# Plain DMA traffic of the projection, attention and routing phases moved from the GpSimd queue to the Sync queue, with the K/V spills and the pad-row zeroing issued later

A Trainium2 kernel in Tile, reviewed for correctness before it was run.

## The reference

~~~python
import jax, jax.numpy as jnp
from jax import lax
import numpy as np
D_MODEL = 1024
BATCH = 1
SEQ = 1024
DEPTH = 1
D_CONV = D_MODEL // 2
D_POOL = D_MODEL // 2
D_SC = D_MODEL // 2
CONV_A_K = 31
SC_K = 3
POOL_WINDOWS = (2, 4, 8, 16)
N_POOL_GROUPS = len(POOL_WINDOWS)
POOL_GROUP_DIM = D_POOL // N_POOL_GROUPS
POOL_OUT_DIM = D_MODEL // N_POOL_GROUPS
MAX_WINDOW = max(POOL_WINDOWS)
N_BRANCH = 3
PROJ_SPLITS = (D_CONV, 2 * D_CONV, 2 * D_CONV + D_POOL, 2 * D_CONV + D_POOL + D_SC,
               2 * D_CONV + D_POOL + 2 * D_SC, 2 * D_CONV + D_POOL + 3 * D_SC)
D_IN_PROJ = 2 * D_CONV + D_POOL + 3 * D_SC + N_BRANCH * D_MODEL
N_MEM = 256
XATTN_HEADS = 4
XATTN_HEAD_DIM = D_MODEL // XATTN_HEADS
MOE_GROUPS = 4
EXPERTS_PER_GROUP = 4
N_EXPERTS = MOE_GROUPS * EXPERTS_PER_GROUP
EXPERT_TOP_K = 2
D_EXPERT = D_MODEL // 4
EPS = 1e-6
kernel_name = "hybrid_gated_conv_pool_shortconv_hiermoe"
def rmsnorm(x, g):
    xf = x.astype(jnp.float32)
    y = xf * lax.rsqrt(jnp.mean(xf * xf, axis=-1, keepdims=True) + EPS)
    return (y * g.astype(jnp.float32)).astype(x.dtype)
def layernorm(x, g, b):
    xf = x.astype(jnp.float32)
    mu = jnp.mean(xf, axis=-1, keepdims=True)
    var = jnp.mean(jnp.square(xf - mu), axis=-1, keepdims=True)
    y = (xf - mu) * lax.rsqrt(var + EPS)
    return (y * g.astype(jnp.float32) + b.astype(jnp.float32)).astype(x.dtype)
def causal_dwconv(u, w):
    k = w.shape[0]
    u_pad = jnp.pad(u, ((0, 0), (k - 1, 0), (0, 0)))
    return lax.conv_general_dilated(
        u_pad, w[:, None, :].astype(u.dtype), window_strides=(1,), padding='VALID',
        dimension_numbers=('NWC', 'WIO', 'NWC'), feature_group_count=u.shape[-1])
def multiscale_pool_minus_token(u):
    s = u.shape[1]
    uf = u.astype(jnp.float32)
    cs = jnp.cumsum(uf, axis=1)
    cs_pad = jnp.pad(cs, ((0, 0), (MAX_WINDOW, 0), (0, 0)))
    t = jnp.arange(s, dtype=jnp.int32)
    outs = []
    for i, w in enumerate(POOL_WINDOWS):
        c0, c1 = i * POOL_GROUP_DIM, (i + 1) * POOL_GROUP_DIM
        prev = cs_pad[:, MAX_WINDOW - w:MAX_WINDOW - w + s, c0:c1]
        cnt = jnp.minimum(t + 1, w).astype(jnp.float32)[None, :, None]
        outs.append((cs[:, :, c0:c1] - prev) / cnt - uf[:, :, c0:c1])
    return jnp.concatenate(outs, axis=-1).astype(u.dtype)
def gated_branch_mixer(h, w_in, conv_a_w, conv_a_b, ln_a_g, ln_a_b, w_a_out,
                       w_pool_grp, pool_scale, conv_c_w, w_c_out, w_o):
    bsz, s, _ = h.shape
    proj = h @ w_in
    a_val, a_gate, u_pool, c_x, c_b, c_c, g = jnp.split(proj, PROJ_SPLITS, axis=-1)
    a = a_val * jax.nn.sigmoid(a_gate)
    a = causal_dwconv(a, conv_a_w) + conv_a_b
    a = jax.nn.silu(layernorm(a, ln_a_g, ln_a_b)) @ w_a_out
    p = multiscale_pool_minus_token(u_pool).reshape(bsz, s, N_POOL_GROUPS, POOL_GROUP_DIM)
    p = jnp.einsum('bsgc,gco->bsgo', p, w_pool_grp).reshape(bsz, s, D_MODEL) * pool_scale
    c = (c_b * causal_dwconv(c_c * c_x, conv_c_w)) @ w_c_out
    gates = jax.nn.sigmoid(g).reshape(bsz, s, N_BRANCH, D_MODEL)
    merged = gates[:, :, 0] * a + gates[:, :, 1] * p + gates[:, :, 2] * c
    return merged @ w_o
def memory_cross_attention(h, mem_n, w_xq, w_xkv, w_xo):
    bsz, s, _ = h.shape
    q = (h @ w_xq).reshape(bsz, s, XATTN_HEADS, XATTN_HEAD_DIM)
    k, v = jnp.split(mem_n @ w_xkv, 2, axis=-1)
    k = k.reshape(bsz, N_MEM, XATTN_HEADS, XATTN_HEAD_DIM)
    v = v.reshape(bsz, N_MEM, XATTN_HEADS, XATTN_HEAD_DIM)
    scores = jnp.einsum('bshd,bmhd->bhsm', q, k).astype(jnp.float32) * (XATTN_HEAD_DIM ** -0.5)
    probs = jax.nn.softmax(scores, axis=-1).astype(v.dtype)
    o = jnp.einsum('bhsm,bmhd->bshd', probs, v).reshape(bsz, s, D_MODEL)
    return o @ w_xo
def hierarchical_moe(h, w_rg, b_rg, w_re, b_re, w_e_gate, w_e_up, w_e_down):
    bsz, s, d = h.shape
    t = h.reshape(-1, d)
    n = t.shape[0]
    p_grp = jax.nn.softmax((t @ w_rg + b_rg).astype(jnp.float32), axis=-1)
    g_val, g_idx = lax.top_k(p_grp, 1)
    le = (t @ w_re + b_re).astype(jnp.float32).reshape(n, MOE_GROUPS, EXPERTS_PER_GROUP)
    le_sel = jnp.take_along_axis(le, g_idx[:, :, None], axis=1)[:, 0]
    p_exp = jax.nn.softmax(le_sel, axis=-1)
    e_val, e_idx = lax.top_k(p_exp, EXPERT_TOP_K)
    e_val = e_val / jnp.sum(e_val, axis=-1, keepdims=True)
    weight = g_val * e_val
    eid = g_idx * EXPERTS_PER_GROUP + e_idx
    gate = jnp.sum(jax.nn.one_hot(eid, N_EXPERTS, dtype=jnp.float32) * weight[..., None], axis=1)
    act = jax.nn.silu(jnp.einsum('nd,edf->nef', t, w_e_gate)) * jnp.einsum('nd,edf->nef', t, w_e_up)
    act = act * gate[:, :, None].astype(act.dtype)
    out = jnp.einsum('nef,efd->nd', act, w_e_down)
    return out.reshape(bsz, s, d)
def setup_inputs(seed: int = 0) -> dict:
    key = jax.random.key(seed)
    ks = jax.random.split(key, 32)
    f32 = jnp.float32
    def nrm(k, shape, scale):
        return jax.random.normal(k, shape, f32) * scale
    def gain(k, shape):
        return 1.0 + 0.02 * jax.random.normal(k, shape, f32)
    L = DEPTH
    return {
        "x": nrm(ks[0], (BATCH, SEQ, D_MODEL), 1.0),
        "mem": nrm(ks[1], (BATCH, N_MEM, D_MODEL), 1.0),
        "norm_mix_g": gain(ks[2], (L, D_MODEL)),
        "w_in": nrm(ks[3], (L, D_MODEL, D_IN_PROJ), D_MODEL ** -0.5),
        "conv_a_w": nrm(ks[4], (L, CONV_A_K, D_CONV), CONV_A_K ** -0.5),
        "conv_a_b": nrm(ks[5], (L, D_CONV), 0.02),
        "ln_a_g": gain(ks[6], (L, D_CONV)),
        "ln_a_b": nrm(ks[7], (L, D_CONV), 0.02),
        "w_a_out": nrm(ks[8], (L, D_CONV, D_MODEL), D_CONV ** -0.5),
        "w_pool_grp": nrm(ks[9], (L, N_POOL_GROUPS, POOL_GROUP_DIM, POOL_OUT_DIM), POOL_GROUP_DIM ** -0.5),
        "pool_scale": gain(ks[10], (L, D_MODEL)),
        "conv_c_w": nrm(ks[11], (L, SC_K, D_SC), SC_K ** -0.5),
        "w_c_out": nrm(ks[12], (L, D_SC, D_MODEL), D_SC ** -0.5),
        "w_o": nrm(ks[13], (L, D_MODEL, D_MODEL), D_MODEL ** -0.5),
        "norm_x_g": gain(ks[14], (L, D_MODEL)),
        "norm_mem_g": gain(ks[15], (L, D_MODEL)),
        "w_xq": nrm(ks[16], (L, D_MODEL, D_MODEL), D_MODEL ** -0.5),
        "w_xkv": nrm(ks[17], (L, D_MODEL, 2 * D_MODEL), D_MODEL ** -0.5),
        "w_xo": nrm(ks[18], (L, D_MODEL, D_MODEL), D_MODEL ** -0.5),
        "norm_ffn_g": gain(ks[19], (L, D_MODEL)),
        "w_rg": nrm(ks[20], (L, D_MODEL, MOE_GROUPS), D_MODEL ** -0.5),
        "b_rg": nrm(ks[21], (L, MOE_GROUPS), 0.01),
        "w_re": nrm(ks[22], (L, D_MODEL, N_EXPERTS), D_MODEL ** -0.5),
        "b_re": nrm(ks[23], (L, N_EXPERTS), 0.01),
        "w_e_gate": nrm(ks[24], (L, N_EXPERTS, D_MODEL, D_EXPERT), D_MODEL ** -0.5),
        "w_e_up": nrm(ks[25], (L, N_EXPERTS, D_MODEL, D_EXPERT), D_MODEL ** -0.5),
        "w_e_down": nrm(ks[26], (L, N_EXPERTS, D_EXPERT, D_MODEL), D_EXPERT ** -0.5),
        "norm_f_g": gain(ks[27], (D_MODEL,)),
    }
def reference(x, mem, norm_mix_g, w_in, conv_a_w, conv_a_b, ln_a_g, ln_a_b, w_a_out,
              w_pool_grp, pool_scale, conv_c_w, w_c_out, w_o, norm_x_g, norm_mem_g,
              w_xq, w_xkv, w_xo, norm_ffn_g, w_rg, b_rg, w_re, b_re,
              w_e_gate, w_e_up, w_e_down, norm_f_g):
    for l in range(DEPTH):
        h = rmsnorm(x, norm_mix_g[l])
        x = x + gated_branch_mixer(h, w_in[l], conv_a_w[l], conv_a_b[l], ln_a_g[l], ln_a_b[l],
                                   w_a_out[l], w_pool_grp[l], pool_scale[l], conv_c_w[l],
                                   w_c_out[l], w_o[l])
        x = x + memory_cross_attention(rmsnorm(x, norm_x_g[l]), rmsnorm(mem, norm_mem_g[l]),
                                       w_xq[l], w_xkv[l], w_xo[l])
        x = x + hierarchical_moe(rmsnorm(x, norm_ffn_g[l]), w_rg[l], b_rg[l], w_re[l], b_re[l],
                                 w_e_gate[l], w_e_up[l], w_e_down[l])
    return rmsnorm(x, norm_f_g)
_drawn_inputs = setup_inputs
def setup_inputs(seed=0):
    import zlib
    import numpy as np
    out = dict(_drawn_inputs(seed))
    spreads = {}
    factors = {'conv_a_b': 2.671,
     'ln_a_g': 3.425,
     'ln_a_b': 3.757,
     'pool_scale': 4.154,
     'norm_x_g': 5.939,
     'norm_mem_g': 4.805,
     'b_rg': 64.0,
     'b_re': 64.0,
     'norm_f_g': 9.689,
     'norm_ffn_g': 8.0}
    for name, (base, spread) in spreads.items():
        noise = np.random.default_rng([zlib.crc32(name.encode()), seed]).standard_normal(out[name].shape)
        drawn = base * np.exp(spread * noise) if base else spread * noise
        out[name] = __import__('jax').numpy.asarray(drawn.astype(out[name].dtype))
    for name, factor in factors.items():
        out[name] = (out[name] * factor).astype(out[name].dtype)
    return out
~~~

## The kernel before

This version passed the check below.

Parts that the change does not touch are left out, as marked.

~~~python
from contextlib import ExitStack
import concourse.bass as bass
import concourse.tile as tile
from concourse import mybir
from concourse.bass import ds
from concourse.masks import make_identity
from concourse._compat import with_exitstack
F32 = mybir.dt.float32
F32R = mybir.dt.float32r
BF16 = mybir.dt.bfloat16
I32 = mybir.dt.int32
AF = mybir.ActivationFunctionType
OP = mybir.AluOpType
AX = mybir.AxisListType
PSUM = bass.MemoryType.PSUM
DRAM = bass.MemoryType.DRAM
P = 128
D = 1024
S = 1024
KD = D // P
NT = S // P
NMEM = 256
NH = 4
NE = 16
TAPS = 31
PADA = TAPS - 1
PADP = 16
EPS = 1e-6
BIG = 1e30
NBLK = S // P
ORDER = [0, 4, 8, 12, 1, 5, 9, 13, 2, 6, 10, 14, 3, 7, 11, 15]
NF = 14
NB_MORE = NF * (NBLK - 2) + (NE - NF) * NBLK
CW = {}
# ... lines 35 to 39 left out
NCOL = _off
# ... lines 41 to 53 left out
class Stream:
# ... lines 55 to 66 left out
    def load_to(self, n):
        n = min(n, len(self.items))
        while self.n_dma < n:
            i = self.n_dma
            src = self.items[i][0]
            r = self.raws_of(i)
            if isinstance(r, tuple):
                pool, tag, nb = r
                r = pool.tile([P, D], F32, tag=tag, bufs=nb, name=f"raw{i}")
            r = r[:, :src.shape[1]]
            self.queue.dma_start(r, src)
            self.raw[i] = r
            self.n_dma += 1
    def split_to(self, n):
# ... lines 81 to 83 left out
        while self.n_split < n:
            i = self.n_split
            pool, th, tl, nb = self.rings_of(i)
            hi = pool.tile([P, D], F32R, tag=th, bufs=nb, name=f"wh{i}")
            lo = pool.tile([P, D], F32R, tag=tl, bufs=nb, name=f"wl{i}")
            raw = self.raw.pop(i)
            w = raw.shape[1]
            hi = hi[:, :w]
# ... lines 92 to 109 left out
def kernel_body(ctx: ExitStack, tc: tile.TileContext, x, mem, rows, cols, w_in, w_ac,
                             w_pool, w_o, w_q, w_kv, w_xo, w_r, b_r, w_e, out):
    nc = tc.nc
    ctx.enter_context(tc.manual_schedule())
    pe, act, dve, pool_e = nc.tensor, nc.scalar, nc.vector, nc.gpsimd
    dram = ctx.enter_context(tc.tile_pool(name="dram", bufs=1, space=DRAM))
    kv_d = dram.tile([4, P, D], F32, name="kv_d")
    x1_d = dram.tile([S, D], F32, name="x1_d")
    t_d = dram.tile([S + P, D], F32, name="t_d")
    x2_d = dram.tile([S + P, D], F32, name="x2_d")
    blk_d = dram.tile([NB_MORE * P + P, 2], I32, name="blk_d")
    row_d = dram.tile([NB_MORE * P, 6], I32, name="row_d")
    const = ctx.enter_context(tc.tile_pool(name="const", bufs=1))
    psums = ctx.enter_context(ExitStack())
    acc = psums.enter_context(tc.tile_pool(name="acc", bufs=3, space=PSUM))
    sm = psums.enter_context(tc.tile_pool(name="sm", bufs=2, space=PSUM))
    small = ctx.enter_context(tc.tile_pool(name="small", bufs=2))
    def acc_tile(name):
        t = acc.tile([P, D], F32, tag="acc", name=name)
# ... lines 129 to 131 left out
    ident = const.tile([P, P], F32, name="ident")
    colt = const.tile([P, NCOL + 1], F32, name="colt")
    onesm = const.tile([P, P], F32, name="onesm")
# ... lines 135 to 138 left out
    def rstd_of(ss, name, n=1, unit=None, y=None, base=EPS):
        unit = unit or dve
        pool = small if y is None else mo
        v = pool.tile([P, NT], F32, tag="v", bufs=2, name=f"v_{name}")[:, :n]
        q = pool.tile([P, NT], F32, tag="q", bufs=2, name=f"q_{name}")[:, :n]
        if y is None:
            y = pool.tile([P, NT], F32, tag="y", bufs=2, name=f"y_{name}")[:, :n]
# ... lines 146 to 160 left out
    def sumsq(src, junk, name):
        ss = small.tile([P, 1], F32, tag="ss", name=f"ss_{name}")
        act.activation(junk, src, AF.Square, accum_out=ss)
        return ss
    def transposes(src, name, n=8):
        ps = acc_tile(f"tr_{name}")
        for k in range(n):
            pe.transpose(ps[:, k * P:(k + 1) * P], src[:, k * P:(k + 1) * P], ident)
        return ps
    def split_into(dst, src):
        act.copy(dst.hi, src)
        dve.tensor_tensor(dst.lo, src, dst.hi.bitcast(F32), op=OP.subtract)
    def chan_of(j):
        return merged[:, :, j * P:(j + 1) * P]
# ... lines 175 to 177 left out
    hpool = mix.enter_context(tc.tile_pool(name="hpool", bufs=1, reuse_waits="tile"))
    hT = Split(hpool.tile([P, KD, S], F32R, name="hTh"), hpool.tile([P, KD, S], F32R, name="hTl"))
    wpool = mix.enter_context(tc.tile_pool(name="wpool", bufs=3, reuse_waits="tile"))
    pre = ExitStack()
    pp = pre.enter_context(tc.tile_pool(name="pp", bufs=1, reuse_waits="tile"))
    memT = Split(pp.tile([P, KD, NMEM], F32R, name="memTh"), pp.tile([P, KD, NMEM], F32R, name="memTl"))
    g_mix = pp.tile([P, D], F32, name="g_mix")
    xr = {}
    def load_rows(key, src, queue):
        t = pp.tile([P, D], F32, tag="xr", bufs=5, name=f"xr_{key}")
        xr[key] = t
        queue.dma_start(t, src)
    def x_load(i):
        load_rows(i, x[i * P:(i + 1) * P, :], nc.sync)
    load_rows("m0", mem[0:P, :], nc.sync)
    nc.sync.dma_start(colt[:, 0:NCOL], cols)
    load_rows("m1", mem[P:2 * P, :], nc.sync)
    items = [(w_kv[i], None) for i in range(16)]
    st = Stream(nc, wpool, "raw", [(wpool, "wh", "wl", 3), (pp, "w2h", "w2l", 2)], items, nc.sync)
    st.raws_of = lambda i: (pp, "raw2", 1) if i % 4 == 3 else (wpool, "raw", 3)
    st.units_of = lambda i: (act, pool_e if i in (0, 7, 9, 11, 13, 15) else dve)
# ... lines 199 to 206 left out
    junk = pp.tile([P, D], F32, name="junk")
# ... lines 208 to 210 left out
    def prep_square(key, b, i, n):
        if i == 0:
            sums[b] = small.tile([P, n], F32, tag="ssb", name=f"ssb{b}")
# ... lines 214 to 216 left out
    def prep_scale(key, b, i, g):
        xn = pp.tile([P, D], F32, tag="xn", bufs=2, name=f"xn_{key}")
        dve.scalar_tensor_tensor(xn, xr[key], rstds[b][:, i:i + 1], g, op0=OP.mult, op1=OP.mult)
        xn_of[key] = xn
    def prep_tr(key):
        xn_of[key] = transposes(xn_of[key], key)
    def prep_ev(key, dst):
        split_into(dst, k8(xn_of.pop(key)))
    mps = [acc_tile(f"tr_m{h}") for h in range(2)]
    for i in range(2):
# ... lines 227 to 229 left out
    for h in range(2):
        src = {4 * h + k: mps[h][:, k * NMEM:(k + 1) * NMEM] for k in range(4)}
        for k in src:
            act.activation(memT.hi[:, k, :], src[k], AF.Copy, scale=col("gm", k))
        if h == 0:
            st.split_to(1)
        for k in src:
            dve.scalar_tensor_tensor(memT.lo[:, k, :], src[k], col("gm", k), memT.hi[:, k, :].bitcast(F32),
                                     op0=OP.mult, op1=OP.subtract)
    st.split_to(3)
# ... lines 240 to 243 left out
    st.load_to(7)
    nc.sync.dma_start(g_mix, rows[0:1, :].to_broadcast([P, D]))
    prep_rstd("m", 2)
    rbm = pp.tile([P, NMEM], F32, name="rbm")
    diag = pp.tile([P, 2, P], F32, name="diag")
    for i in range(2):
        dve.tensor_scalar(diag[:, i, :], ident, rstds["m"][:, i:i + 1], None, op0=OP.mult)
    def mem_scale():
        ps = sm.tile([P, 512], F32, tag="sm", name="rbm_ps")
# ... lines 253 to 270 left out
    def xstep():
        for f in xplan.pop(xat[0], []):
            f()
        xat[0] += 1
    mst_items = []
    W_ITEM = {}
# ... lines 277 to 281 left out
    T_AV, T_AG, T_U, T_CX, T_CB, T_CC, T_GA, T_GP, T_GC = 0, 4, 8, 12, 16, 20, 24, 32, 40
# ... lines 283 to 288 left out
            add_in(T_U + q)
            add_in(T_GP + 2 * q)
            add_in(T_GP + 2 * q + 1)
            add_item(("pool", q), w_pool[q])
    for i in range(4):
        add_in(T_CX + i)
        add_in(T_CC + i)
        add_in(T_CB + i)
    for br, tg in ((1, T_GC), (0, T_GA)):
        for j in range(8):
            add_in(tg + j)
            if j % 2 == 0:
                add_item(("out", br, j // 2), w_ac[br, j // 2])
    mst = Stream(nc, wpool, "raw", [(wpool, "wh", "wl", 3)], mst_items, nc.sync)
    for c in range(16):
        st.load_to(c + 5)
        st.split_to(c + 3)
        if c % 4 == 0:
            ps = acc_tile(f"kv{c}")
        w = st.get(c)
        o = ps[:, (c % 4) * NMEM:(c % 4 + 1) * NMEM]
        if c == 0:
            for k in range(KD):
                pe.matmul(o, lhsT=w.hi[:, k * P:(k + 1) * P], rhs=memT.hi[:, k, :], start=k == 0, stop=False)
                pe.matmul(o, lhsT=w.hi[:, k * P:(k + 1) * P], rhs=memT.lo[:, k, :], start=False, stop=False)
            for k in range(KD):
                pe.matmul(o, lhsT=w.lo[:, k * P:(k + 1) * P], rhs=memT.hi[:, k, :], start=False, stop=k == KD - 1)
        else:
            for k in range(KD):
                mm3(nc, [o], w[:, k * P:(k + 1) * P], [memT[:, k, :]], k == 0, k == KD - 1)
        if c == 3:
            mem_scale()
        if c == 13:
            mst.load_to(2)
        if c == 15:
            mst.split_to(1)
        xstep()
        if c % 4 == 3:
            ev = pp.tile([P, D], F32, tag="ev", bufs=2, name=f"kvev{c}")
            dve.tensor_tensor(ev.rearrange("p (c m) -> p c m", c=4), ps.rearrange("p (c m) -> p c m", c=4),
                              rbm[:, None, :].to_broadcast([P, 4, NMEM]), op=OP.mult)
            pool_e.dma_start(kv_d[c // 4], ev)
    while xplan:
        xstep()
    mst.split_to(2)
    pre.close()
    mg_pool = ctx.enter_context(tc.tile_pool(name="mg", bufs=1, side="right", reuse_waits="tile"))
    merged = mg_pool.tile([P, NT, D], F32, name="merged")
    apool = ExitStack()
    ap_ = apool.enter_context(tc.tile_pool(name="convp", bufs=1, side="right", reuse_waits="tile"))
    mp = mix.enter_context(tc.tile_pool(name="mp", bufs=1, reuse_waits="tile"))
    def tmp_tile(name, w=D):
        t = mp.tile([P, D + PADP], F32, tag="tmp", bufs=4, name=name)
        return t[:, :w]
    zeros = merged[:, 7, :]
    pool_e.memset(zeros, 0.0)
    for dst in (t_d, x2_d, out):
        pool_e.dma_start(dst[S:S + P, :], zeros)
    fillers = []
    def fill(n):
        for _ in range(n):
            if fillers:
                fillers.pop(0)()
    conv = [ap_.tile([P, S], F32, name=f"conv{i}") for i in range(4)]
    def queue_conv(i, glu):
        def tap0():
            dve.tensor_scalar(conv[i], glu[:, 0:S], col("conv_w", i * TAPS), col("conv_b", i),
                              op0=OP.mult, op1=OP.add)
        fillers.append(tap0)
        for k in range(1, TAPS):
            fillers.append(lambda k=k: dve.scalar_tensor_tensor(
                conv[i], glu[:, k:k + S], col("conv_w", i * TAPS + k), conv[i], op0=OP.mult, op1=OP.add))
    steps = []
    def proj(key, ev, nfill):
        def mm():
            w = mst.get(W_ITEM[key])
# ... lines 365 to 374 left out
            return ps
        steps.append((W_ITEM[key], mm, ev, nfill))
    sig = {}
    def ev_sig(key):
# ... lines 379 to 383 left out
    def stage_a(i):
        proj(("in", T_AG + i), ev_sig(("a", i)), 5)
        def ev(ps):
            glu = ap_.tile([P, PADA + S], F32, tag="glu", bufs=2, name=f"glu{i}")
            pool_e.memset(glu[:, 0:PADA], 0.0)
            dve.tensor_tensor(glu[:, PADA:PADA + S], ps, sig.pop(("a", i)), op=OP.mult)
            queue_conv(i, glu)
        proj(("in", T_AV + i), ev, 5)
    def stage_p(g):
        w = 2 << g
        bh = mp.tile([P, S], F32R, tag="bh", bufs=4, name=f"ph{g}")
        bl = mp.tile([P, S], F32R, tag="bl", bufs=4, name=f"pl{g}")
# ... lines 396 to 418 left out
        for q in range(2):
            j = 2 * g + q
            def mm(j=j, q=q):
# ... lines 422 to 424 left out
                return ps
            def ev(ps, j=j):
                dve.scalar_tensor_tensor(chan_of(j), k8(ps), col("pool_s", j), k8(sig.pop(("p", j))),
                                         op0=OP.mult, op1=OP.mult)
            steps.append((W_ITEM[("pool", g)], mm, ev, 0))
    cbr = []
    def stage_c1(i):
# ... lines 432 to 445 left out
        def ev_b(ps):
            c = loc["c"]
            dve.tensor_tensor(c, ps, c, op=OP.mult)
            b = Split(mp.tile([P, S], F32R, tag="bh", bufs=4, name=f"cbh{i}"),
                      mp.tile([P, S], F32R, tag="bl", bufs=4, name=f"cbl{i}"))
# ... lines 451 to 455 left out
    def stage_out(br, tg, j, bvec):
# ... lines 457 to 464 left out
        def mm_halves():
            w = mst.get(W_ITEM[("out", br, j // 2)])
            pss = []
            for c0 in (0, 512):
                ps = sm.tile([P, 512], F32, tag="sm", name=f"pso{br}_{j}_{c0}")
# ... lines 470 to 474 left out
        def ev_halves(pss):
            s = k8(sig.pop((br, j)))
            for h, ps in enumerate(pss):
                sh = s[:, 4 * h:4 * h + 4, :]
# ... lines 479 to 481 left out
        if tg == T_GA and j == 7:
            steps.append((W_ITEM[("out", br, j // 2)], mm_halves, ev_halves, 0))
            return
        def ev(ps):
            s = sig.pop((br, j))
            dve.tensor_tensor(s, ps, s, op=OP.mult)
            dve.tensor_tensor(chan_of(j), chan_of(j), k8(s), op=OP.add)
        steps.append((W_ITEM[("out", br, j // 2)], mm, ev, 1))
    sbr = []
    def ln_queue():
        loc = {}
        def sum4(dst, srcs):
            dve.tensor_tensor(dst, srcs[0], srcs[1], op=OP.add)
            return [lambda s=s: dve.tensor_tensor(dst, dst, s, op=OP.add) for s in srcs[2:]]
        def f_sum():
            loc["t"] = tmp_tile("lnsum")
# ... lines 498 to 500 left out
        def f_red(h, name):
            ps = sm.tile([P, 512], F32, tag="sm", name=f"{name}{h}")
# ... lines 503 to 567 left out
    def split_s():
        fill(len(fillers))
        for i in range(4):
            b = Split(mp.tile([P, S], F32R, tag="bh", bufs=4, name=f"sh{i}"),
                      mp.tile([P, S], F32R, tag="bl", bufs=4, name=f"sl{i}"))
            split_into(b, conv[i])
            sbr.append(b)
    a_items = [(w_o[k], None) for k in range(KD)] + [(kv_d[k], None) for k in range(2)] \
        + [(w_q[k], None) for k in range(KD)] + [(kv_d[2 + k], None) for k in range(2)] \
        + [(w_xo[k], None) for k in range(KD)] + [(w_e[e, q], None) for e in range(NE) for q in range(6)]
    for n, (wi, mm, ev, nf) in enumerate(steps):
        if n == ln_at:
            fill(len(fillers))
            ln_queue()
        if n == s_at:
            split_s()
            apool.close()
            w0p = ctx.enter_context(tc.tile_pool(name="w0p", bufs=1, side="right", reuse_waits="tile"))
            ast = Stream(nc, wpool, "raw", [(w0p, "wh3", "wl3", 3)], a_items, nc.sync)
        if n in (s_at + 6, s_at + 9, s_at + 12):
            ast.split_to((n - s_at) // 3 - 1)
        ahead = max(s[0] for s in steps[:n + 3])
        mst.load_to(ahead + 2)
        mst.split_to(ahead + 1)
        ps = mm()
        fill(nf)
        ev(ps)
    mix.close()
    rp = ctx.enter_context(tc.tile_pool(name="rp", bufs=1, reuse_waits="tile"))
    att = ExitStack()
    xpool = att.enter_context(tc.tile_pool(name="xpool", bufs=1, reuse_waits="tile"))
    sml = att.enter_context(tc.tile_pool(name="sml", bufs=2, reuse_waits="tile"))
    atp = att.enter_context(tc.tile_pool(name="atp", bufs=1, reuse_waits="tile"))
    pool_e.memset(atp.tile([P, 64], F32, name="shift"), 0.0)
    ringp = ctx.enter_context(tc.tile_pool(name="ringp", bufs=1, side="right", reuse_waits="tile"))
    NB = 9
    ring_a = (w0p, "wh3", "wl3", 3)
    ring_b = (ringp, "wh9", "wl9", NB)
    I_KT, I_WQ, I_VT, I_XO, EW = 8, 10, 18, 20, 28
# ... lines 607 to 631 left out
    def ring_tile(i, name):
        pool, th, tl, nb = ring_a if i < 3 else ring_b
        return Split(pool.tile([P, D], F32R, tag=th, bufs=nb, name=f"{name}h{i}"),
                     pool.tile([P, D], F32R, tag=tl, bufs=nb, name=f"{name}l{i}"))
    grow = xpool.tile([P, D], F32, name="grow")
    w_rt = xpool.tile([P, KD, 20], F32, name="w_rt")
    b_rt = xpool.tile([P, 20], F32, name="b_rt")
    iota256 = xpool.tile([P, 256], F32, name="iota256")
    desc = xpool.tile([P, NE], F32, name="desc")
    trif = xpool.tile([P, P], F32, name="trif")
    tri = xpool.tile([P, P], BF16, name="tri")
    tokp = rp.tile([P, 2, NT], F32, name="tokp")
    tokr = rp.tile([P, 2, NT, 3], F32, name="tokr")
    ones = rp.tile([P, P], BF16, name="ones")
    oneh = xpool.tile([P, 2, NT, 2 * P], BF16, name="oneh")
    w12 = rp.tile([P, 2, NT], F32, name="w12")
    lg = rp.tile([P, NT, 20], F32, name="lg")
    s1 = rp.tile([P, NT, NE], F32, name="s1")
    s2 = rp.tile([P, NT, NE], F32, name="s2")
    gs = rp.tile([P, NT, 4], F32, name="gs")
    gm = rp.tile([P, NT], F32, name="gm")
    m1 = rp.tile([P, NT], F32, name="m1")
    m2 = rp.tile([P, NT], F32, name="m2")
    r12 = rp.tile([P, 2, NT], F32, name="r12")
    msum = rp.tile([P, NE], BF16, name="msum")
    idxf = rp.tile([P, 2, NE], F32, name="idxf")
    toki = rp.tile([P, 2, NE], I32, name="toki")
    wslot = rp.tile([P, 2, NE], F32, name="wslot")
    cnti = rp.tile([P, NE + 4], I32, name="cnti")
    cntf = rp.tile([P, NE + 4], F32, name="cntf")
    res = {}
    def res_load(g, src):
        t = atp.tile([P, D], F32, tag="res", bufs=3, name=f"res{g}")
        pool_e.dma_start(t, src[(g % NT) * P:(g % NT + 1) * P, :])
        res[g] = t
    def routing_loads():
        pool_e.dma_start(grow, rows[1:2, :].to_broadcast([P, D]))
        pool_e.dma_start(w_rt, w_r)
        pool_e.dma_start(b_rt, b_r.to_broadcast([P, 20]))
        small_int = dict(allow_small_or_imprecise_dtypes=True)
        pool_e.iota(iota256, pattern=[[1, 256]], base=0, channel_multiplier=0, **small_int)
        pool_e.iota(desc, pattern=[[-1, NE]], base=NE, channel_multiplier=0, **small_int)
        pool_e.iota(tokp[:, 0, :], pattern=[[0, NT]], base=0, channel_multiplier=1, **small_int)
        pool_e.iota(tokp[:, 1, :], pattern=[[P, NT]], base=0, channel_multiplier=0, **small_int)
        pool_e.iota(idxf, pattern=[[0, 2], [0, NE]], base=S, channel_multiplier=1, **small_int)
        for k in range(2):
            pool_e.iota(tokr[:, k, :, 1:3], pattern=[[P, NT], [P, 2]], base=-S, channel_multiplier=0, **small_int)
        pool_e.iota(trif, pattern=[[1, P]], base=0, channel_multiplier=-1, **small_int)
    def routing_consts():
        for k in range(KD):
            dve.tensor_scalar(w_rt[:, k, :], w_rt[:, k, :], col("gf", k), None, op0=OP.mult)
        dve.tensor_scalar(tri, trif, 0.0, None, op0=OP.is_gt)
        dve.memset(ones, 1.0)
        dve.memset(msum, 0.0)
    def row_tile(name):
        t = atp.tile([P, D], F32, tag="xn", bufs=3, name=name)
        return t
    def act_split(name):
        return Split(atp.tile([P, KD, P], F32R, tag="ah", bufs=2, name=f"ah{name}"),
                     atp.tile([P, KD, P], F32R, tag="al", bufs=2, name=f"al{name}"))
    def slot(t):
        return k8(merged[:, t, :])
    live = {}
    def post_norm(ps, g, dst, key):
        r = res[g]
        dve.tensor_tensor(r, ps, r, op=OP.add)
        t = g % NT
        pool_e.dma_start(dst[t * P:(t + 1) * P, :], r)
        xn = row_tile(f"xn{key}{t}")
        return r, xn, sumsq(r, xn, f"{key}{t}")
    def w_norm(t):
        x1, xn, ss = live.pop(("x1", t))
        dve.tensor_scalar(xn, x1, rstd_of(ss, f"w{t}"), None, op0=OP.mult)
        live["w", t] = xn
    def post_w(ps, t):
        live["x1", t] = post_norm(ps, t, x1_d, "w")
    def tr_back(key, t):
        ps = transposes(live.pop((key, t)), f"{key}{t}")
        act.copy(slot(t), k8(ps))
    def post_s(ps, t):
        sc = 1.0 / 16.0
        mx = sml.tile([P, NH], F32, tag="mx", name=f"mx{t}")
        sums = sml.tile([P, NH], F32, tag="sums", name=f"sums{t}")
# ... lines 715 to 722 left out
    def s_norm(t):
        pr, sums = live.pop(("e", t))
        dve.reciprocal(sums, sums)
        for h in range(NH):
            sl = slice(h * NMEM, (h + 1) * NMEM)
            dve.tensor_scalar(pr[:, sl], pr[:, sl], sums[:, h:h + 1], None, op0=OP.mult)
        live["s", t] = pr
    def post_v(ps, t):
        x2, xn, ss = post_norm(ps, 16 + t, x2_d, "v")
        r = rstd_of(ss, f"v{t}")
        live["v", t] = r
        live["x2", t] = x2, xn, r
    def v_norm(t):
        x2, xn, r = live.pop(("x2", t))
        dve.scalar_tensor_tensor(xn, x2, r, grow, op0=OP.mult, op1=OP.mult)
        pool_e.dma_start(t_d[t * P:(t + 1) * P, :], xn)
    def first_max(vals, n, sel, mx, name):
        q = sml.tile([P, NE], F32, tag="fm", name=f"fm_{name}")
        qm = sml.tile([P, 1], F32, tag="fmm", name=f"fmm_{name}")
        dve.tensor_reduce(mx, vals, axis=AX.X, op=OP.max)
        dve.scalar_tensor_tensor(q[:, :n], vals, mx, desc[:, :n], op0=OP.is_equal, op1=OP.mult)
        dve.tensor_reduce(qm, q[:, :n], axis=AX.X, op=OP.max)
        dve.tensor_scalar(sel, q[:, :n], qm, None, op0=OP.is_equal)
    def v_tr(t):
        ps = transposes(res[16 + t], f"v{t}")
        tT = row_tile(f"tT{t}")
        act.copy(tT, ps)
        live["vt", t] = tT
    def logits(pr, tT, ks):
        for k in ks:
            pe.matmul(pr[:, 0:20], lhsT=tT[:, k * P:(k + 1) * P], rhs=w_rt[:, k, :], start=k == 0, stop=k == KD - 1)
    def v_logits(t):
        pr = sm.tile([P, 512], F32, tag="sm", name=f"rt{t}")
        logits(pr, live.pop(("vt", t)), range(KD))
        v_choice(t, pr)
    def v_choice(t, pr):
        dve.scalar_tensor_tensor(lg[:, t, :], pr[:, 0:20], live.pop(("v", t)), b_rt, op0=OP.mult, op1=OP.add)
        gsel = sml.tile([P, 4], F32, tag="gsel", name=f"gsel{t}")
        first_max(lg[:, t, 0:4], 4, gs[:, t, :], gm[:, t:t + 1], f"g{t}")
        dve.tensor_scalar(gsel, gs[:, t, :], -1.0, BIG, op0=OP.add, op1=OP.mult)
        ml = sml.tile([P, 4, 4], F32, tag="ml", name=f"ml{t}")
        dve.tensor_tensor(ml, lg[:, t, 4:20].rearrange("p (g e) -> p g e", g=4),
                          gsel[:, :, None].to_broadcast([P, 4, 4]), op=OP.add)
        mlf = ml.rearrange("p g e -> p (g e)")
        first_max(mlf, NE, s1[:, t, :], m1[:, t:t + 1], f"a{t}")
        dve.scalar_tensor_tensor(mlf, s1[:, t, :], -2.0 * BIG, mlf, op0=OP.mult, op1=OP.add)
        first_max(mlf, NE, s2[:, t, :], m2[:, t:t + 1], f"b{t}")
        both = sml.tile([P, NE], BF16, tag="both", name=f"both{t}")
        dve.tensor_tensor(both, s1[:, t, :], s2[:, t, :], op=OP.add)
        live["both", t] = both
    def v_rank(t):
        both = live.pop(("both", t))
        prk = sm.tile([P, 512], F32, tag="sm", name=f"rk{t}")
        pe.matmul(prk[:, 0:NE], lhsT=ones, rhs=msum, start=True, stop=False)
        pe.matmul(prk[:, 0:NE], lhsT=tri, rhs=both, start=False, stop=True)
        dve.tensor_tensor(msum, msum, both, op=OP.add)
        junk = sml.tile([P, NE], F32, tag="junk", name=f"junk{t}")
# ... lines 780 to 787 left out
        for k, s in ((0, s1), (1, s2)):
            si.append(sml.tile([P, 3, NE], BF16, tag=f"si{k}", name=f"si{k}_{t}"))
            dve.tensor_tensor(si[k], s[:, t:t + 1, :].to_broadcast([P, 3, NE]),
                              tokr[:, k, t, :, None].to_broadcast([P, 3, NE]), op=OP.mult)
        live["tok", t] = si
    def v_slots(t):
        si = live.pop(("tok", t))
        pi = sm.tile([P, 512], F32, tag="sm", name=f"pi{t}")
        for b in range(2):
# ... lines 797 to 800 left out
        flat = idxf.rearrange("p b e -> p (b e)")
        dst = toki.rearrange("p b e -> p (b e)") if t == NT - 1 else flat
        dve.tensor_tensor(dst, flat, pi[:, 0:2 * NE], op=OP.add)
    def act_split_of(t, parts=1):
        a = act_split(f"t{t}")
# ... lines 806 to 897 left out
    mid = {}
    T7 = NT - 1
    for t in range(T7):
        for key, f in (((t + 1, 1), v_tr), ((t + 1, 3), v_logits), ((t + 1, 6), v_norm), ((t + 2, 0), v_rank), ((t + 2, 5), v_slots)):
            mid.setdefault(key, []).append(lambda t=t, f=f: f(t))
    for t in range(T7):
        ps = gemm("v", t, wv, mid)
        if t < 6:
# ... lines 906 to 912 left out
    a = state["a"]
    x2 = res[16 + T7]
    xn = row_tile("xnv7")
    xgr, tT7 = merged[:, 7, :], merged[:, 6, :]
    ss = small.tile([P, 1], F32, tag="ss", name="ss_v7a")
    ss2 = small.tile([P, 1], F32, tag="ss", name="ss_v7b")
# ... lines 919 to 922 left out
    def add_half(h):
        dve.tensor_tensor(x2[:, cols(h)], ph[h], x2[:, cols(h)], op=OP.add)
        act.activation(xn[:, cols(h)], x2[:, cols(h)], AF.Square, accum_out=(ss, ss2)[h])
        pool_e.tensor_tensor(xgr[:, cols(h)], x2[:, cols(h)], grow[:, cols(h)], op=OP.mult)
    def tr_half(h):
        if not h:
            seven["tr"] = acc_tile("tr_v7")
        for k in range(4 * h, 4 * h + 4):
            pe.transpose(seven["tr"][:, k * P:(k + 1) * P], x2[:, k * P:(k + 1) * P], ident)
        act.copy(tT7[:, cols(h)], seven["tr"][:, cols(h)])
    steps = {0: [lambda: v_rank(5)], 2: [lambda: v_tr(6)], 5: [lambda: v_logits(6)], 8: [lambda: add_half(0)],
             9: [lambda: v_slots(5)], 11: [lambda: v_rank(6), lambda: v_norm(6)], 13: [lambda: tr_half(0)]}
    for h in range(2):
        for k in range(KD):
            mm3(nc, [ph[h]], a[:, k, :], [wv[k][:, cols(h)]], k == 0, k == KD - 1)
            for f in steps.get(8 * h + k, []):
                f()
    ast.load_to(EW + 2 * T7)
    add_half(1)
    pool_e.dma_start(x2_d[T7 * P:, :][0:P, :], x2)
    dve.tensor_scalar(ss, ss, 1.0 / D, EPS, op0=OP.mult, op1=OP.add)
    rstd7 = rstd_of(ss2, "v7", base=ss)
    rt7 = sm.tile([P, 512], F32, tag="sm", name="rt7")
    logits(rt7, tT7, range(4))
    tr_half(1)
    v_slots(6)
    act.activation(xn, xgr, AF.Copy, scale=rstd7)
    act.dma_start(t_d[T7 * P:S, :], xn)
    logits(rt7, tT7, range(4, 8))
    live["v", T7] = rstd7
    v_choice(T7, rt7)
    v_rank(7)
    v_slots(7)
    ET = mybir.EngineType
    CALC = [ET.PE, ET.Activation, ET.DVE]
    CALC_P = CALC + [ET.Pool]
    pc = sm.tile([P, 512], F32, tag="sm", name="pc")
    pe.matmul(pc[:, 0:NE], lhsT=ones, rhs=msum, start=True, stop=True)
    SLOTS = {"x": (3, 4, 5, 6, 7), "y": (0, 1, 2), "f": (0, 1, 2, 5)}
# ... lines 962 to 973 left out
    def by_rows(e, b, move):
# ... lines 975 to 980 left out
        with cmp.Else():
            move(P // 2, idx[0:P // 2])
    def gather_rows(dst, src, e, b):
        by_rows(e, b, lambda n, idx: pool_e.indirect_dma_start(
            out=dst[0:n], out_offset=None, in_=src[:, :], in_offset=bass.IndirectOffsetOnAxis(ap=idx, axis=0)))
    def add_rows(ys, idx):
        pool_e.indirect_dma_start(out=x2_d[:, :], out_offset=bass.IndirectOffsetOnAxis(ap=idx, axis=0),
                                  in_=ys, in_offset=None, compute_op=OP.add)
    def gather(e, b):
        xg[e, b] = mslot("x")
        gather_rows(xg[e, b], t_d, e, b)
    gather(0, 0)
    dve.tensor_copy(cntf[:, 0:NE], pc[:, 0:NE])
# ... lines 994 to 1003 left out
    ast.split_to(EW + 6)
    def x_tr(src, ps):
        for k in range(KD):
            pe.transpose(ps[k // 4][:, k % 4 * P:(k % 4 + 1) * P], src[:, k * P:(k + 1) * P], ident)
    def x_split(ps, dst):
        for h in range(2):
            split_into(dst[h], ps[h].rearrange("p (k c) -> p k c", k=4))
    def x_in(src, ps, dst):
        x_tr(src, ps)
        x_split(ps, dst)
    def gate_up(xs, w, ps):
        for h in range(2):
# ... lines 1016 to 1021 left out
    wfull = xpool.tile([P, 2, NT, NE], F32, name="wfull")
    wpart = xpool.tile([P, 2, NT, 3, NE], BF16, name="wpart")
    gv = xpool.tile([P, NT], F32, name="gv")
    e4 = xpool.tile([P, NT, 4], F32, name="e4")
    dve.tensor_tensor(e4, lg[:, :, 0:4], gm[:, :, None].to_broadcast([P, NT, 4]), op=OP.subtract)
    act.activation(e4, e4, AF.Exp)
    dve.tensor_tensor(m2, m2, m1, op=OP.subtract)
# ... lines 1029 to 1035 left out
    for k, s in ((0, s1), (1, s2)):
        dve.tensor_tensor(wfull[:, k], s, w12[:, k, :, None].to_broadcast([P, NT, NE]), op=OP.mult)
    for c in range(3):
        dve.tensor_copy(wpart[:, :, :, c, :], wfull)
# ... lines 1040 to 1044 left out
    warm = sm.tile([P, 512], F32, tag="sm", name="warm")
# ... lines 1046 to 1048 left out
    pw = sm.tile([P, 512], F32, tag="sm", name="pw")
# ... lines 1050 to 1065 left out
    mo = ctx.enter_context(tc.tile_pool(name="mo", bufs=1, reuse_waits="tile"))
    def xs_tile(name):
        return [Split(mo.tile([P, 4, P], F32R, tag=f"xh{h}", bufs=2, name=f"xh{h}_{name}"),
                      mo.tile([P, 4, P], F32R, tag=f"xl{h}", bufs=2, name=f"xl{h}_{name}")) for h in range(2)]
    def act_of(ps, name):
        sg = mo.tile([P, 256], F32, tag="sg", bufs=2, name=f"sg{name}")
# ... lines 1072 to 1086 left out
    xs0 = next_in(0, [sm.tile([P, 512], F32, tag="sm", name=f"xe1_{h}") for h in range(2)])
    psums.close()
    bank = ctx.enter_context(tc.tile_pool(name="bank", bufs=1, space=PSUM))
    def bank_tile(name, tag="bank"):
        t = bank.tile([P, 512], F32, tag=tag, bufs={"bank": 4, "at": 2, "y": 2}[tag], name=name)
# ... lines 1092 to 1094 left out
    def act_tiles(name):
        return (bank_tile(f"at{name}", "at"),
                Split(mo.tile([P, 2 * P], F32R, tag="aTh", bufs=3, name=f"aTh{name}"),
                      mo.tile([P, 2 * P], F32R, tag="aTl", bufs=3, name=f"aTl{name}")))
# ... lines 1099 to 1115 left out
    grow2 = mo.tile([P, D], F32, name="grow2")
    fjunk = mo.tile([P, D], BF16, name="fjunk")
    pa, aT = act_tiles("0")
    nsum = mo.tile([P, NT], F32, name="nsum")
    nrstd = mo.tile([P, NT], F32, name="nrstd")
    fsum = mo.tile([P, NE - NF, 2, 2], F32, name="fsum")
    frstd = mo.tile([P, NE - NF, 2], F32, name="frstd")
    N_ITEMS = EW + 6 * NE
    nat, fin = {}, {}
    def norm_load(t):
        pool, tag, nb = raw_of_ring(N_ITEMS + t)
        nat[t] = pool.tile([P, D], F32, tag=tag, bufs=nb, name=f"nat{t}")
        nc.sync.dma_start(nat[t], x2_d[t * P:(t + 1) * P, :])
    def norm_squares(*ts):
        for t in ts:
# ... lines 1131 to 1133 left out
    def norm_scale(*ts):
        for t in ts:
            r = nrstd[:, t:t + 1]
            dve.scalar_tensor_tensor(nat[t], nat[t], r, grow2, op0=OP.mult, op1=OP.mult)
            nc.sync.dma_start(out[t * P:(t + 1) * P, :], nat[t])
    def rows_in(e, b):
        t = mslot("f")
        gather_rows(t, x2_d, e, b)
        fin[e, b] = t
    def rows_out(dst, e, b):
        by_rows(e, b, lambda n, idx: pool_e.indirect_dma_start(
            out=dst[:, :], out_offset=bass.IndirectOffsetOnAxis(ap=idx, axis=0), in_=fin[e, b][0:n], in_offset=None))
    def final_add(ps, e, b):
        for h in range(2):
# ... lines 1148 to 1173 left out
    HOOKS = {
# ... lines 1175 to 1183 left out
    for e in range(NE):
# ... lines 1185 to 1191 left out
        if e == NF - 3:
            nc.sync.dma_start(grow2, rows[2:3, :].to_broadcast([P, D]))
        hook(e, "pre")
        yps = bank_pair(f"y{e}", "y") if last else None
# ... lines 1196 to 1272 left out
    with tc.If(nc.values_load(cnti[0:1, NE:NE + 1], min_val=0, max_val=S) > 2 * P):
        oxs = xs_tile("o")
        oraw = [merged[:, q, :] for q in range(7)]
        ow = [Split(ringp.tile([P, D], F32R, tag="wh9", bufs=NB, name=f"owh{q}"),
                    ringp.tile([P, D], F32R, tag="wl9", bufs=NB, name=f"owl{q}")) for q in range(6)]
        bt = mo.tile([P, 2], I32, name="bt")
        bw = mo.tile([P, 6], I32, name="bw")
# ... lines 1280 to 1324 left out
        with tc.For_i(0, NB_MORE * P, P) as r:
# ... lines 1326 to 1328 left out
            with tc.If(rv < S):
                for q in range(6):
                    pool_e.indirect_dma_start(out=oraw[1 + q], out_offset=None, in_=w_rows[:, :],
                                              in_offset=bass.IndirectOffsetOnAxis(ap=bw[:, q:q + 1], axis=0))
                pool_e.indirect_dma_start(out=oraw[0], out_offset=None, in_=t_d[:, :],
                                          in_offset=bass.IndirectOffsetOnAxis(ap=bt[:, 0:1], axis=0))
                for q in range(6):
# ... lines 1336 to 1351 left out
_ARGS = ["x", "mem", "rows", "cols", "w_in", "w_ac", "w_pool", "w_o", "w_q", "w_kv", "w_xo", "w_r", "b_r", "w_e"]
def _layout(inputs):
# ... lines 1354 to 1359 left out
    def taps(w):
        return w.T.reshape(-1, P, w.shape[0]).transpose(1, 0, 2).reshape(P, -1)
    cinv = np.zeros((4, 16), np.float32)
    for g in range(4):
        for t in range(16):
# ... lines 1365 to 1367 left out
    a["mem"] = v["mem"][0]
    a["rows"] = np.stack([v["norm_mix_g"][0], v["norm_ffn_g"][0], v["norm_f_g"]])
    a["cols"] = np.concatenate([
        taps(v["conv_a_w"][0]), chan(v["conv_a_b"][0], 4), chan(v["ln_a_g"][0], 4), chan(v["ln_a_b"][0], 4),
# ... lines 1372 to 1380 left out
    a["w_xo"] = v["w_xo"][0].reshape(KD, P, D)
    a["w_r"] = np.concatenate([v["w_rg"][0], v["w_re"][0]], axis=1).reshape(KD, P, 20).transpose(1, 0, 2)
    a["b_r"] = np.concatenate([v["b_rg"], v["b_re"]], axis=1)
    gu = np.stack([v["w_e_gate"][0], v["w_e_up"][0]], axis=2).reshape(NE, 4, 2, P, 512)
    gu = gu.transpose(0, 1, 3, 2, 4).reshape(NE, 4, P, D)
    a["w_e"] = np.concatenate([gu, v["w_e_down"][0].reshape(NE, 2, P, D)], axis=1)[ORDER]
    return {n: np.ascontiguousarray(a[n]) for n in _ARGS}
def kernel(**inputs):
# ... lines 1389 to 1393 left out
    for name, a in _layout(inputs).items():
        arrays[f"in_{name}_dram"] = a
        args.append(nc.dram_tensor(f"in_{name}_dram", a.shape, mybir.dt.from_np(a.dtype), kind="ExternalInput").ap())
    args.append(nc.dram_tensor("out_0_dram", (S + P, D), F32, kind="ExternalOutput").ap())
# ... lines 1398 to 1402 left out
~~~

## The change

The change takes ordinary loads and stores off the GpSimd queue, where descriptors are generated in software, and issues them from the Sync queue. GpSimd keeps its iota, memset, multiply and split work and the indirect gathers and scatters. So that a store waiting on VectorE does not hold up weight prefetch, each K/V spill is issued one trip later, behind that trip's weight loads. The three pad-row stores move into the projection loop, after its first loads.

~~~diff
--- before.py
+++ after.py
@@ -299,10 +299,15 @@
             add_in(tg + j)
             if j % 2 == 0:
                 add_item(("out", br, j // 2), w_ac[br, j // 2])
     mst = Stream(nc, wpool, "raw", [(wpool, "wh", "wl", 3)], mst_items, nc.sync)
+    kv_ev = {}
+    def kv_store(c):
+        if c in kv_ev:
+            nc.sync.dma_start(kv_d[c // 4], kv_ev.pop(c))
     for c in range(16):
         st.load_to(c + 5)
+        kv_store(c - 1)
         st.split_to(c + 3)
         if c % 4 == 0:
             ps = acc_tile(f"kv{c}")
         w = st.get(c)
@@ -326,12 +331,13 @@
         if c % 4 == 3:
             ev = pp.tile([P, D], F32, tag="ev", bufs=2, name=f"kvev{c}")
             dve.tensor_tensor(ev.rearrange("p (c m) -> p c m", c=4), ps.rearrange("p (c m) -> p c m", c=4),
                               rbm[:, None, :].to_broadcast([P, 4, NMEM]), op=OP.mult)
-            pool_e.dma_start(kv_d[c // 4], ev)
+            kv_ev[c] = ev
     while xplan:
         xstep()
     mst.split_to(2)
+    kv_store(15)
     pre.close()
     mg_pool = ctx.enter_context(tc.tile_pool(name="mg", bufs=1, side="right", reuse_waits="tile"))
     merged = mg_pool.tile([P, NT, D], F32, name="merged")
     apool = ExitStack()
@@ -341,10 +347,8 @@
         t = mp.tile([P, D + PADP], F32, tag="tmp", bufs=4, name=name)
         return t[:, :w]
     zeros = merged[:, 7, :]
     pool_e.memset(zeros, 0.0)
-    for dst in (t_d, x2_d, out):
-        pool_e.dma_start(dst[S:S + P, :], zeros)
     fillers = []
     def fill(n):
         for _ in range(n):
             if fillers:
@@ -585,8 +589,11 @@
             w0p = ctx.enter_context(tc.tile_pool(name="w0p", bufs=1, side="right", reuse_waits="tile"))
             ast = Stream(nc, wpool, "raw", [(w0p, "wh3", "wl3", 3)], a_items, nc.sync)
         if n in (s_at + 6, s_at + 9, s_at + 12):
             ast.split_to((n - s_at) // 3 - 1)
+        if n == 2:
+            for dst in (t_d, x2_d, out):
+                nc.sync.dma_start(dst[S:S + P, :], zeros)
         ahead = max(s[0] for s in steps[:n + 3])
         mst.load_to(ahead + 2)
         mst.split_to(ahead + 1)
         ps = mm()
@@ -661,14 +668,14 @@
     cntf = rp.tile([P, NE + 4], F32, name="cntf")
     res = {}
     def res_load(g, src):
         t = atp.tile([P, D], F32, tag="res", bufs=3, name=f"res{g}")
-        pool_e.dma_start(t, src[(g % NT) * P:(g % NT + 1) * P, :])
+        nc.sync.dma_start(t, src[(g % NT) * P:(g % NT + 1) * P, :])
         res[g] = t
     def routing_loads():
-        pool_e.dma_start(grow, rows[1:2, :].to_broadcast([P, D]))
-        pool_e.dma_start(w_rt, w_r)
-        pool_e.dma_start(b_rt, b_r.to_broadcast([P, 20]))
+        nc.sync.dma_start(grow, rows[1:2, :].to_broadcast([P, D]))
+        nc.sync.dma_start(w_rt, w_r)
+        nc.sync.dma_start(b_rt, b_r.to_broadcast([P, 20]))
         small_int = dict(allow_small_or_imprecise_dtypes=True)
         pool_e.iota(iota256, pattern=[[1, 256]], base=0, channel_multiplier=0, **small_int)
         pool_e.iota(desc, pattern=[[-1, NE]], base=NE, channel_multiplier=0, **small_int)
         pool_e.iota(tokp[:, 0, :], pattern=[[0, NT]], base=0, channel_multiplier=1, **small_int)
@@ -695,9 +702,9 @@
     def post_norm(ps, g, dst, key):
         r = res[g]
         dve.tensor_tensor(r, ps, r, op=OP.add)
         t = g % NT
-        pool_e.dma_start(dst[t * P:(t + 1) * P, :], r)
+        nc.sync.dma_start(dst[t * P:(t + 1) * P, :], r)
         xn = row_tile(f"xn{key}{t}")
         return r, xn, sumsq(r, xn, f"{key}{t}")
     def w_norm(t):
         x1, xn, ss = live.pop(("x1", t))
@@ -734,9 +741,9 @@
         live["x2", t] = x2, xn, r
     def v_norm(t):
         x2, xn, r = live.pop(("x2", t))
         dve.scalar_tensor_tensor(xn, x2, r, grow, op0=OP.mult, op1=OP.mult)
-        pool_e.dma_start(t_d[t * P:(t + 1) * P, :], xn)
+        nc.sync.dma_start(t_d[t * P:(t + 1) * P, :], xn)
     def first_max(vals, n, sel, mx, name):
         q = sml.tile([P, NE], F32, tag="fm", name=f"fm_{name}")
         qm = sml.tile([P, 1], F32, tag="fmm", name=f"fmm_{name}")
         dve.tensor_reduce(mx, vals, axis=AX.X, op=OP.max)
@@ -938,9 +945,9 @@
             for f in steps.get(8 * h + k, []):
                 f()
     ast.load_to(EW + 2 * T7)
     add_half(1)
-    pool_e.dma_start(x2_d[T7 * P:, :][0:P, :], x2)
+    nc.sync.dma_start(x2_d[T7 * P:, :][0:P, :], x2)
     dve.tensor_scalar(ss, ss, 1.0 / D, EPS, op0=OP.mult, op1=OP.add)
     rstd7 = rstd_of(ss2, "v7", base=ss)
     rt7 = sm.tile([P, 512], F32, tag="sm", name="rt7")
     logits(rt7, tT7, range(4))
~~~

## The check

The check is the build for the chip, then a run in the instruction-level simulator with its race detector on. The run must end, and the outputs must be finite and agree with the reference within bounds. The ways it can end:

A. it passes
B. a data race: two accesses to the same memory (SBUF, PSUM or DRAM) that nothing orders, a PSUM bank conflict among them
C. a semaphore race: a wait that different increments can meet, or an increment or clear that is not ordered with a wait and can change what the wait sees
D. deadlock or hang: instructions wait on each other for ever, whether the build finds the cycle, the simulator stops, or the run times out
E. NaN or inf turns up in an output or on the way
F. wrong values: finite, but they differ from the reference by more than the check allows
G. a read of memory that was never written or still holds another tile's data, or an access out of bounds
H. the build refuses the kernel: no space, an operand or instruction that the hardware rules do not allow, or a check of the builder such as low-precision accumulation
I. the chip stops the program with an error

## The review, before the run

The Sync queue is in order and now mixes weight prefetch with stores that wait on compute. The main question is therefore a cycle through that queue. After it come tile lifetimes around the two relocated groups of stores, and then DRAM ordering.

**K/V spills.**
- `kv_ev[c]` is set at c = 3, 7, 11 and 15. `kv_store(c - 1)` fires at c = 4, 8 and 12, and `kv_store(15)` follows the loop. That is four spills for four rows of `kv_d`; at c = 0 the key -1 is absent.
- Tag `ev` has `bufs=2`. The tile of c = 11 takes the slot of c = 3, whose store was issued at c = 4. The tile of c = 15 takes the slot of c = 7, whose store was issued at c = 8. Both releases come earlier in the code.
- `kv_store(15)` stands before `pre.close()`, so whatever reuses the memory of `pp` still sees that reader.
- `kv_d` is a DRAM tile. Its readers in `a_items` come much later and get a completion wait.

**Does a spill block its own producer?**
- At c = 4 the queue holds `st.load_to(9)` and then the store of `ev` 3. That store needs the c = 3 matmuls and `rbm`, both issued earlier.
- On entry to trip c, items through c+1 are split and items through c+4 are loaded. Three raw tiles are outstanding against 3 + 1 raw slots, so the visible prefetch waits only on earlier splits.
- `mst.load_to(2)` at c = 13 takes the slots of items 12 and 13. Their split is `split_to(16)` in the same trip, ahead of it.

**Zero rows.**
- `zeros` is `merged[:, 7, :]`, set by the Pool memset and now read by three Sync DMAs at `n == 2`.
- The danger is a write to `chan_of(j)` before that point. The first such write is the pool branch's `ev`, which needs the `T_U` projection and a `T_GP` sigmoid step before it.
- It can therefore be no earlier than step 2, and the stores are issued before step 2's `mm()` and `ev`. The source is still zero.
- The later VectorE write to `merged` must wait for all three reads. That also orders the `out[S:S + P]` store before the much later Pool scatter into `out`, even if `out` itself is not tracked.

**Phase A DRAM traffic.**
- `post_norm` stores into `x1_d`, and `res_load` reads it back from the same queue. The Trainium skill (DMA: Bandwidth & Descriptors) says one queue does not order two dependent DMAs. Tile tracks the DRAM tile and waits on completion, so this does not rest on queue order.
- `t_d` and `x2_d` are written from Sync, with the last `t_d` block from ACT as before. The Pool gathers and accumulating scatters read or update `[:, :]` of the same tiles, so they wait on every store.

**Phase A slots.**
- `res` has three slots. For t = 0 to 5, `x2` of tile t is last used by `v_norm(t)` at hook (t+1, 6).
- `xn` also has three slots, and the `t_d` store now frees one from the Sync queue. With alternating `xn` and `tT` tiles, even if `tT1` at hook (2, 1) needed the store issued at (1, 6), that store is earlier.
- This place deserves the least trust. The calls to `res_load` and most `ast.load_to` calls are left out. If one of those loads waited on a release issued later in the code, a store queued behind it could close a cycle.
- Against that, `manual_schedule()` is on, the visible prefetch counts all look backward, and no phase A call changes position. Backward waits alone cannot form a cycle.

**Operand rules.** Every moved DMA is F32 to F32, without cast, accumulate or PSUM operand. The casting and accumulating forms are the ones the skill's DMA page ties to GpSimd. Row broadcasts from `nc.sync` already exist for `g_mix` and `grow2`. `w_rt` matches the `[P, KD, 20]` layout of `w_r`.

**Other checks.**
- Numerics: no arithmetic changes.
- Uninitialised reads: the pad rows of `t_d` and `x2_d` are still written before any gather.
- Semaphores: all are Tile's. ACT and Sync DMAs already coexisted.
- PSUM: no access is added or moved.

Chances: A 82%, B 4%, C 1%, D 8%, E 1%, F 1%, G 1%, H 1%, I 1%.

Forecast: A

## The result

The version passed the check. It also gave the right result on a Trainium2 chip.

## Which parts matter

Each of these was run through the same check:

- the change without its part at lines 589 to 670 (from `ahead = max(s[0] for s in steps[:n + 3])`) of the kernel before: produced NaN or inf ("NonfiniteError: t_d_61 has 6144 nan elements, 4.6875% of the runs that the gather moves")
- the change without its part at lines 699 to 699 (from `pool_e.dma_start(dst[t * P:(t + 1) * P, :], r)`) of the kernel before: passed the check
- the change without its part at lines 738 to 942 (from `pool_e.dma_start(t_d[t * P:(t + 1) * P, :], xn)`) of the kernel before: passed the check

## Why

**Pad rows.** `idxf` starts from `base=S, channel_multiplier=1`, so a slot that receives no token keeps an index in rows S to S+P, the pad rows. Gathers read those rows of `t_d`. The change removes the three Pool stores after the memset and puts them back under `if n == 2:` as `nc.sync.dma_start(dst[S:S + P, :], zeros)`.

The run without the part that holds these stores decides how much depends on them. It stops with "t_d_61 has 6144 nan elements, 4.6875% of the runs that the gather moves". A gather of 128 rows of 1024 moves 131072 elements, and 6144 of them is 4.6875%. That is the size of six whole rows. With the old stores removed and the new ones absent, the pad rows of `t_d` were never written.

**The source of the zeros.** `zeros` is `merged[:, 7, :]`, and every `chan_of(j)` covers part of it. The first such write is the pool branch's `dve.scalar_tensor_tensor(chan_of(j), k8(ps), ...)`. It needs a `T_U` projection step and a gate step before it, so it cannot precede step 2. The stores stand ahead of step 2's `mm()` and `ev(ps)`. VectorE's later write waits for the three reads of the tile. Had the stores been placed after a pool step's `ev`, they would have copied finite branch data into the pad rows. That was not run.

**K/V spills.** `kv_store(c - 1)` fires at c = 4, 8 and 12, and `kv_store(15)` follows the loop: four spills for four rows of `kv_d`. Tag `ev` has `bufs=2`. In code order, the store of c = 3 comes in trip 4 and the third allocation of `ev` in trip 11, so the slot is released before it is wanted.

Had all four stores been left until after the loop, the VectorE write at c = 11 would have stood first as the waiter. The holder, the store of c = 3, would have come later in the code. That could be a deadlock over slots, if the Sync queue could not reach that store without VectorE's later work; it was not run. `kv_store(15)` stands before `pre.close()`, so `ev` is still a live tile of `pp` when it is read.

**Sync queue order.** The queue now carries stores that wait on compute between weight loads. At each visible place the store waits on work earlier in the code, and the visible `st` and `mst` loads wait on earlier splits.

**DRAM tiles across queues.** Two runs bear on this. Without the `post_norm` part, its stores go back to the Pool queue while `res_load` stays on Sync, and the check passes. Without the part from `v_norm` to the last `x2_d` store, those stores go back to Pool, and it passes too. So neither group has to share a queue with the other moved DMAs. The first fits completion waits on `x1_d` and argues against reliance on queue order; the second puts the `t_d` stores on the same queue as the gathers that read them, so it says less.

**Not settled.** No run leaves out the K/V parts. The failing run also put `res_load` and the routing loads back on Pool, so it says nothing separate about them. Most `ast.load_to` calls and the calls of `res_load` are among the lines left out, so their slot counts rest on the pass alone.

## On a chip

The result states that this version was also right on a Trainium2 chip, so the main question is closed for that run; the timings that other runs may meet are not shown. The Trainium skill (DMA: Bandwidth & Descriptors) says that DMAs on one queue may finish their writes out of order and that only the full semaphore count means the data has landed, so every store-then-load pair moved here rests on those waits, whatever order one run happened to take.

## The review in hindsight

The forecast was right. The deciding step was to order each relocated store against both neighbours: "The first such write is the pool branch's `ev`" for the zeros, and the `bufs=2` count for the spills. The line that the pad rows "are still written before any gather" names a condition that the result depends on, as the run without those stores showed.

The claim that the `x1_d` path "does not rest on queue order" is supported by the run that put the `post_norm` stores back on Pool and passed.

One step has a wrong trip. The review says of items 12 and 13: "Their split is `split_to(16)` in the same trip, ahead of it." `split_to(c + 3)` newly splits item c+2, so item 12 is split at c = 10 and item 13 at c = 11; `split_to(16)` at c = 13 adds only item 15. The slots are free earlier than stated, so the conclusion stands.

The phrase "On entry to trip c" also mixes two moments: for c = 3 to 11, items through c+4 are loaded only after that trip's `load_to(c + 5)`. The three outstanding tiles are counted correctly at that later point for c = 2 to 11. By the printed calls, trips 0 and 1 have four outstanding, items 3 to 6, because of `st.load_to(7)`; these still fit the 3 + 1 slots.

## What to carry to other kernels

When the stores that initialise padding are moved, check that they still exist, that they precede the first write over their source, and that they precede the first gather that can index the padding; leaving them out here gave NaN. When a store is deferred past its producer, count the slots of its source tag from the store's new place in the code. When DMAs move to another queue, look for completion waits between dependent transfers, because sharing a queue does not order a write with a later read.
